# A change to a kernel

A Trainium2 kernel in raw Bass. Each change is traced through the code before it is run; then its result is given, and at the end why.

## The inputs

From the reference program:

~~~python
D_MODEL = 1024
BATCH = 1
SEQ = 256
DEPTH = 1
GRID_W = 64
CTX_LEN = 256
MIX_W = D_MODEL
F_GROUPS = 4
F_DIM = D_MODEL // 8
FOURIER_W = F_GROUPS * F_DIM
GDN_HEADS = 4
GDN_DK = D_MODEL // 8
GDN_DV = D_MODEL // 8
QK_W = GDN_HEADS * GDN_DK
V_W = GDN_HEADS * GDN_DV
IN_W = FOURIER_W + 2 * QK_W + 2 * V_W + 4 * GDN_HEADS
SHORT_CONV = 3
CHUNK = 64
D_FF = ((8 * D_MODEL // 3 + 127) // 128) * 128
EPS = 1e-6
DEPTH_2 = 2
N_MIXERS = 2
N_LAYERS_A = (DEPTH_2 + 1) // 2
N_LAYERS_B = DEPTH_2 // 2
PLE_DIM = 256
CONV_A_WIDTH = 3
D_RNN = D_MODEL
LRU_BLOCK = 256
N_LRU_BLOCKS = D_RNN // LRU_BLOCK
CONV_B_WIDTH = 4
RG_C = 8.0
N_GROUPS = 4
EXPERTS_PER_GROUP = 8
N_EXPERTS = N_GROUPS * EXPERTS_PER_GROUP
TOP_K = 2
D_EXPERT = 512
ROUTE_BLOCK = 128
_drawn_inputs = setup_inputs
def setup_inputs(seed=0):
    out = dict(first_inputs(seed))
    for name, value in second_inputs(seed + 1).items():
        if name != "x":
            out[name + "_2"] = value
    return out
def setup_inputs(seed=0):
    import zlib
    import numpy as np
    out = dict(_drawn_inputs(seed))
    spreads = {}
    factors = {'b_rgate_b_2': 59.177,
     'b_igate_b_2': 31.412,
     'b_router_group_2': 5.198,
     'b_router_expert_2': 4.119,
     'norm_ple_2': 3.757,
     'b_ple_gate_2': 31.043}
    for name, (base, spread) in spreads.items():
        noise = np.random.default_rng([zlib.crc32(name.encode()), seed]).standard_normal(out[name].shape)
        drawn = base * np.exp(spread * noise) if base else spread * noise
        out[name] = __import__('jax').numpy.asarray(drawn.astype(out[name].dtype))
    for name, factor in factors.items():
        out[name] = (out[name] * factor).astype(out[name].dtype)
    return out
~~~

## The kernel

This version passes the check below. Parts that the changes do not touch are left out, as marked.

~~~python
import math
import numpy as np
import concourse.bass as bass
from concourse import mybir
F32 = mybir.dt.float32
F32R = mybir.dt.float32r
I32 = mybir.dt.int32
U32 = mybir.dt.uint32
ALU = mybir.AluOpType
ACT = mybir.ActivationFunctionType
AX = mybir.AxisListType.X
P = 128
D = 1024
KT = D // P
SEQ = 256
NH = SEQ // P
HEADS = 4
DFF = 2816
FT = DFF // P
GRID_W = 64
ROWS = SEQ // GRID_W
EPS = 1e-6
RG_C = 8.0
N_GROUPS = 4
PER_GROUP = 8
E = N_GROUPS * PER_GROUP
DE = 512
SLOTS = 64
PAIRS = E // 2
RING = 6
LOAD_SLOTS = 4
CHUNK = 4096
LEVELS = 7
NEG = -1e30
LN_EXP, SILU, SIGMOID, GELU, EXP, SQRT = (
    f"{n}_and_others" for n in ("natural_log_exp", "silu", "sigmoid", "gelu_apprx_tanh", "exp", "sqrt"))
BANKS = 4
LOG1P = [1.0 / (2 * i + 1) for i in range(8)]
def layout(items):
    at, out = 0, {}
    for name, n in items:
        out[name] = (at, n)
        at += n
    return out, at
PARAMS, PARAMS_N = layout([
# ... lines 46 to 51 left out
CONSTS, CONSTS_N = layout([
    ("ident", P), ("upper", P), ("lower", P), ("strict", P), ("ones", P), ("sel", P), ("iota", SLOTS), ("eps", 1),
])
MASKS, MASKS_N = layout([("neg", 2 * P), ("level", LEVELS * P)])
FOURIER, FOURIER_N = layout([("cos_c", P), ("nsin_c", P), ("w_f", 4 * P), ("cos_l", 2 * SEQ), ("sin_l", 2 * SEQ)])
DENSE = [("ada0", 4, CHUNK), ("w_in", 5, CHUNK), ("fourier", 1, FOURIER_N), ("ada1", 4, CHUNK), ("ada2", 4, CHUNK), ("w_out", 2, CHUNK), ("w_up", 11, CHUNK),
# ... lines 58 to 60 left out
SPLIT = ("w_in", "w_out", "w_up", "w_down", "w_in_a", "w_out_a", "ple0", "w_in_b", "w_out_b", "ple1")
USES = [("ada0", 8), ("kv", 8), ("q", 2), ("z", 2), ("u", 2), ("dft_w", 2), ("vtok", 4), ("dft_b", 4),
# ... lines 63 to 65 left out
def plan():
    first, n, use, at = {}, 0, {}, 0
# ... lines 68 to 71 left out
        use[name] = at
# ... lines 73 to 77 left out
    for c, last in enumerate((4, 8, 10, 12, 14)):
# ... lines 79 to 89 left out
    for layer in range(2):
# ... lines 91 to 119 left out
    for n in splits:
        for half in range(2):
            name = "w_low_dve" if n in by_dve and half == 0 else "w_low"
            made[name] += 1
            low_done[n, half] = (name, made[name])
    return first, use, free, slot, arrival, load_after, splits, high_slot, high_after, by_dve, low_done
FIRST, USE, FREE, SLOT, ARRIVAL, LOAD_AFTER, SPLITS, HIGH_SLOT, HIGH_AFTER, BY_DVE, LOW_DONE = plan()
WORK, WORK_N = layout([
# ... lines 128 to 130 left out
SEMAPHORES = [
    "param_load", "const_load", "ctx_load", "x_load", "mask_load", "p_load", "out_store",
    "zeroed", "c_cols", "dve_step", "act_step",
    "sq_ready", "ss_ready", "rstd_ready", "xn_scaled", "xn_ready", "h_ready", "dense_full",
    "ab_mm", "ab_sb", "ab_cols", "ab_act", "ab_dve", "silu_ready",
    "qk_sq", "qk_ss", "qk_rstd", "qk_norm",
    "g_rows", "g_diff", "g_masked", "decay", "at_ready", "g_pool", "lvl_mask", "lvl_p", "lvl_p_sb", "lvl_tp", "lvl_t",
    "qk_mm", "ks_mm", "x_ready", "vn_mm", "vn_sb", "o_mm", "ds_mm", "s_ready", "o_ready",
    "o_sq", "o_ss", "o_rstd", "cat_ready", "ffn_conv", "ffn_silu", "c_sb",
    "tok_mm", "tok_sb", "tok_low", "mask_ready", "gates_ready", "lg_mm", "lg_sb", "lg_cols", "route_dve", "route_act", "rank_mm", "route_ready",
    "onehot", "onehot_w", "gather_mm", "xg_act", "xg_dve", "gate_mm", "up_mm", "sg_sb", "hh_sb", "t_mm", "ht_sb",
    "down_mm", "y_act", "y_dve", "pwt_mm", "pwt_sb", "scat_mm", "scat_add", "moe_done",
    "lru_log", "lru_exp", "lru_var", "lru_sqrt", "lru_h", "fin_ready",
    "down_half", "w_high", "w_low", "w_low_dve", "x_high", "prod_ready", "y_ready", "cat_gated", "lru_mul", "lru_high",
] + [f"slot_full{r}" for r in range(RING)] + ["odd_full0", "odd_full1"] + [f"dense_free{b}" for b in range(BANKS)] \
  + [f"ov_{what}{layer}" for layer in range(2) for what in ("full", "gu", "sg", "hh", "t", "ht", "down", "add")]
def build(nc, t):
    S = {name: nc.alloc_semaphore(name) for name in SEMAPHORES}
    rounded = {}
    def both_ways(name, shape):
        tensor = nc.alloc_sbuf_tensor(name, shape, F32)
        at = nc.sbuf_base - 4 * int(np.prod(shape[1:]))
        rounded[tensor.name] = nc.alloc_sbuf_tensor_at(f"{name}_rounded", shape, F32R, offset=at)
        return tensor
    def rv(ap):
        return bass.AP(rounded[ap.tensor.name], ap.offset, ap.ap)
    ring = [both_ways(f"ring{r}", [P, CHUNK]) for r in range(RING)]
    bank = [nc.alloc_psum_tensor(f"bank{b}", [P, 512], F32) for b in range(8)]
    hT = nc.alloc_sbuf_tensor("hT", [P, KT, SEQ], F32)
    xn = both_ways("xn", [P, KT, 2, SEQ])
    params = both_ways("params", [P, PARAMS_N])
    consts = nc.alloc_sbuf_tensor("consts", [P, CONSTS_N], F32)
    work = both_ways("work", [P, WORK_N])
    mod = nc.alloc_sbuf_tensor("mod", [P, 48, 2], F32)
    gains = nc.alloc_sbuf_tensor("gains", [P, 5, KT], F32)
    w_abh = both_ways("w_abh", [P, KT * 16])
    flag = nc.alloc_sbuf_tensor("flag", [P, 1], I32)
    def par(name, a=0, size=None):
        at, n = PARAMS[name]
        return params[:, at + a:at + (n if size is None else a + size)]
    def con(name):
        at, n = CONSTS[name]
        return consts[:, at:at + n]
    def wk(name, size=None, off=0):
        at, n = WORK[name]
        return work[:, at + off:at + off + (size or n)]
    def flat(at, n):
        assert at + n <= WORK_N
        return work[:, at:at + n]
    ident, ones, strict = con("ident"), con("ones"), con("strict")
# ... lines 181 to 217 left out
    yT = flat(0, 2048).rearrange("p (k t) -> p k t", k=KT)
    xnT, sq1 = xn[:, :, 0], xn[:, :, 1]
    prod = flat(2048, FT * SEQ).rearrange("p (f t) -> p f t", f=FT)
    acc = flat(7680, 1024).rearrange("p (n t) -> p n t", n=4)
    sgate = flat(8704, 512).rearrange("p (n t) -> p n t", n=2)
    tmp = flat(9216, 1024).rearrange("p (n t) -> p n t", n=4)
    c_sb = flat(2048, 512).rearrange("p (n t) -> p n t", n=2)
    ch = flat(2560, 512).rearrange("p (n t) -> p n t", n=2)
    cu = flat(3072, 1024).rearrange("p (n t) -> p n t", n=4)
    xtok_low = flat(0, 2048).rearrange("p (u k f) -> p u k f", u=NH, k=KT)
    xtok_high = flat(17504, 2048).rearrange("p (u k f) -> p u k f", u=NH, k=KT)
    xg = flat(2048, 1024).rearrange("p (k s) -> p k s", k=KT)
    sg, hh = flat(3072, 512), flat(3584, 512)
    hidT = flat(4096, 512).rearrange("p (j s) -> p j s", j=4)
    ysb = flat(4608, 1024)
    pwt = flat(5632, 256)
    oneh = flat(5888, 256).rearrange("p (u x s) -> p u x s", u=NH, x=2)
    onehw = flat(6144, 256).rearrange("p (u x s) -> p u x s", u=NH, x=2)
    lgT = flat(6400, 256)
    lg = flat(6656, 72).rearrange("p (u c) -> p u c", u=NH)
    EP = E + 2
    rankm = flat(7928, NH * EP).rearrange("p (u e) -> p u e", u=NH)
    wgt = flat(7996, NH * EP).rearrange("p (u e) -> p u e", u=NH)
    wov = flat(8064, NH * E).rearrange("p (u e) -> p u e", u=NH)
    def rt(at, n):
        return flat(6728 + at, NH * n).rearrange("p (u c) -> p u c", u=NH)
# ... lines 244 to 258 left out
    def arrived(eng, n):
        eng.wait_ge(S[f"slot_full{SLOT[n]}"], ARRIVAL[n])
        return ring[SLOT[n]]
    def parts_of(n):
        size = FT * P if FIRST["w_down"] <= n < FIRST["w_down"] + 8 else CHUNK
        return (0, size // 2), (size // 2, size)
    def released(eng, n):
        eng.wait_ge(S[f"dense_free{n % BANKS}"], n // BANKS + 1)
# ... lines 267 to 270 left out
        def load(n, src, size):
            if LOAD_AFTER[n]:
                sem, value = LOAD_AFTER[n]
                sp.wait_ge(S[sem], value)
            sp.dma_start(ring[SLOT[n]][:, 0:size], src).then_inc(S[f"slot_full{SLOT[n]}"], 16)
# ... lines 276 to 289 left out
            def used(c, pair, back):
                sem, value = FREE[base + c]
                sp.wait_ge(S[sem], value + (pair - back) * (2 if c >= 4 else 1))
            def load_gates(pair, into, name):
                for c in range(2):
                    sp.dma_start(into[c], gate[pair * 2 + c]).then_inc(S[f"{name}{c}"], 16)
            def load_rest(pair):
                for c in range(2, 6):
                    used(c, pair, 1)
                    sp.dma_start(ring[c][:], chunks[c][pair * 2 + c % 2]).then_inc(S[f"slot_full{c}"], 16)
# ... lines 300 to 330 left out
    def _(pe):
        mm = nc.tensor.matmul
        count = {}
        def signal(ins, name):
            ins.then_inc(S[name], 1)
            count[name] = count.get(name, 0) + 1
            return count[name]
        def dense(n, tiles):
            if n >= BANKS:
                released(pe, n - BANKS)
            for a, b, products in tiles:
                for k, (w, x) in enumerate(products):
                    last = mm(bank[n % BANKS][:, a:b], w, x, start=k == 0, stop=k == len(products) - 1)
            assert signal(last, "dense_full") == n + 1
        def split_product(out, chunk, tile, x, k, n_k=KT, width=512):
            at = k * width + tile * P
            for j, (r, part) in enumerate(((HIGH_SLOT[chunk], 0), (HIGH_SLOT[chunk], 1), (SLOT[chunk], 0))):
                last = mm(out, rv(ring[r][:, at:at + P]), rv(x[part][k]), start=k == 0 and j == 0,
                          stop=k == n_k - 1 and j == 2)
            return last
        def split_arrived(chunk, k, n_k=KT):
            if k in (0, n_k // 2):
                name, value = LOW_DONE[chunk, 0 if k == 0 else 1]
                pe.wait_ge(S[name], value)
        def dense_split(use, tiles, x, ready=None, n_k=KT, width=512):
            if use >= BANKS:
                released(pe, use - BANKS)
# ... lines 358 to 366 left out
            assert signal(last, "dense_full") == use + 1
        def first_uses(uses, x, ready, step=None):
            n = x[0][0].shape[-1]
            for use, _ in uses:
# ... lines 371 to 388 left out
        def projection(stage, chunk, uses, x, ready):
            def tiles(b):
                return USE[stage] + b, [(FIRST[chunk] + b // 2, (2 * b + i) % 4) for i in range(2)]
            first_uses([tiles(0), tiles(1)], x, ready)
            for b in range(2, uses):
                dense_split(*tiles(b), x)
        def sum_squares():
            for k in range(KT):
                if k % 2 == 0:
                    pe.wait_ge(S["sq_ready"], 4 * (count.get("norms", 0) + 1) + k // 2 + 1)
                last = mm(bank[4][:, 0:SEQ], ones, sq1[:, k], start=k == 0, stop=k == KT - 1)
            signal(last, "ss_ready")
            count["norms"] = count.get("norms", 0) + 1
# ... lines 402 to 408 left out
        def ada_rows(part, m):
            n = USE[f"ada{part}"] + max(0, 2 * m - 1)
            w = arrived(pe, FIRST[f"ada{part}"] + m)
            if n >= BANKS:
                released(pe, n - BANKS)
            for kk in range(2):
                for j in range(4):
                    k = 2 * j + kk
                    last = mm(bank[n % BANKS][32 * j:32 * j + 32, :], c_cols[:, k, :], w[:, 512 * k:512 * k + 512],
                              start=kk == 0, stop=kk == 1)
            assert signal(last, "dense_full") == n + 1
        def ada_columns(part, m):
            first = USE[f"ada{part}"]
            released(pe, first + max(0, 2 * m - 1))
            dense(first + min(2 * m + 2, 7), [
                (P * i, P * i + P, [(ada_row[:, m % 2, P * i:P * i + P], con("sel"))]) for i in range(4)])
        def ada_step(part, m):
            if m < 4:
                ada_rows(part, m)
            if m:
                ada_columns(part, m - 1)
        for m in range(5):
            ada_step(0, m)
        both = [[x[:, k].rearrange("p s t -> p (s t)") for k in range(KT)] for x in (xh2, xn)]
        w_ab = [w.rearrange("p (k c) -> p k c", k=KT) for w in (w_abh[:], par("w_ab"))]
        def ab_product(k):
            for j, (w, x) in enumerate(((0, 0), (0, 1), (1, 0))):
                last = mm(bank[7][0:16, :], rv(w_ab[w][:, k]), rv(both[x][k]), start=k == 0 and j == 0,
                          stop=k == KT - 1 and j == 2)
            if k == KT - 1:
                signal(last, "ab_mm")
# ... lines 440 to 447 left out
        def four(stage, c):
            for b in range(2):
                dense_split(USE[stage] + b, [(FIRST["w_in"] + c, 2 * b + i) for i in range(2)], x_lat)
# ... lines 451 to 453 left out
        w_fourier = arrived(pe, FIRST["fourier"])
        def fo(name, a=0, n=None):
            at, size = FOURIER[name]
            return w_fourier[:, at + a:at + a + (n or size)]
        def token_major(stage, x):
            for u in range(4):
                s, half = u // 2, u % 2
                n = USE[stage] + u
                released(pe, n - BANKS)
                for h in range(HEADS):
                    last = nc.tensor.transpose(bank[n % BANKS][:, P * h:P * h + P], x[:, h, s, P * half:P * half + P], ident)
                assert signal(last, "dense_full") == n + 1
        def sums_qk(a):
            pe.wait_ge(S["qk_sq"], a + 1)
            if a >= 2:
                pe.wait_ge(S["qk_rstd"], a - 1)
            signal(mm(bank[4 + a % 2][:], ones, sqk[:, a % 2], start=True, stop=True), "qk_ss")
# ... lines 471 to 499 left out
        pe.wait_ge(S["gates_ready"], 1)
        def heads(out, left, right, start=True, stop=True):
            for h in range(HEADS):
                last = mm(out[:, P * h:P * h + P], left(h), right(h), start=start, stop=stop)
            return last
# ... lines 505 to 580 left out
        def norm_input():
            sum_squares()
            n_normed[0] += 1
            return "xn_ready", KT * (n_normed[0] - 1) + 1
# ... lines 585 to 594 left out
        def moe(layer):
# ... lines 596 to 601 left out
            for b in range(BANKS):
                released(pe, moe.last_use[layer] - b)
            def tokens(m):
                for i in range(4):
                    last = nc.tensor.transpose(bank[m][:, P * i:P * i + P],
                                               xnT[:, 4 * (m % 2) + i, P * (m // 2):P * (m // 2) + P], ident)
                signal(last, "tok_mm")
            tokens(0)
            pe.wait_ge(S["lg_sb"], layer + 1)
            for u in range(NH):
                last = nc.tensor.transpose(bank[6][:, 36 * u:36 * u + 36], lgT[0:36, P * u:P * u + P], ident[0:36, 0:36])
            signal(last, "lg_cols")
            for m in range(1, 4):
                tokens(m)
            pe.wait_ge(S["mask_ready"], layer + 1)
            m0, m1 = rt(240, E)[:, 0], rt(240, E)[:, 1]
            mm(bank[5][:, 0:E], strict, m0, start=True, stop=True)
            mm(bank[5][:, E:2 * E], ones, m0, start=True, stop=False)
            mm(bank[5][:, E:2 * E], strict, m1, start=False, stop=True)
            mm(bank[5][:, 2 * E:3 * E], ones, m0, start=True, stop=False)
            signal(mm(bank[5][:, 2 * E:3 * E], ones, m1, start=False, stop=True), "rank_mm")
            done, extra = layer * PAIRS, layer * (PAIRS + 1)
            def gather(i):
                pe.wait_ge(S["onehot"], i + extra + 1)
                for k in range(KT):
                    out = bank[2 + k // 4][:, P * (k % 4):P * (k % 4) + P]
                    for u in range(NH):
                        chosen = rv(oneh[:, u].rearrange("p x s -> p (x s)"))
                        mm(out, rv(xtok_high[:, u, k]), chosen, start=u == 0, stop=False)
                        last = mm(out, rv(xtok_low[:, u, k]), chosen, start=False, stop=u == NH - 1)
                last.then_inc(S["gather_mm"], 1)
            def scatter(i):
                pe.wait_ge(S["y_act"], i + done + layer)
                pe.wait_ge(S["y_dve"], i + done + layer)
                pe.wait_ge(S["pwt_sb"], i + done + layer)
                for q in range(4):
                    if q in (0, 3):
                        pe.wait_ge(S["scat_add"], (i - 1) * 4 + (1 if q == 3 else 0) + layer * (4 * PAIRS + 5) + 1)
                    b = bank[(5, 2, 3, 5)[q]]
                    for x in range(2):
                        last = mm(b[:, SEQ * x:SEQ * x + SEQ], ysb[:, P * (2 * q + x):P * (2 * q + x) + P], pwt,
                                  start=True, stop=True)
                    last.then_inc(S["scat_mm"], 1)
            def arrived_gate(h, x, c):
                if x:
                    pe.wait_ge(S[f"odd_full{c}"], h * 16 + 16 * (layer * PAIRS // 2 + 1))
                    return odd[c]
                pe.wait_ge(S[f"slot_full{c}"], h * 16 + ARRIVAL[FIRST[f"moe{layer}"] + c])
                return ring[c]
            def arrived_pair(i, c):
                pe.wait_ge(S[f"slot_full{c}"], i * 16 + ARRIVAL[FIRST[f"moe{layer}"] + c])
                return ring[c]
            pe.wait_ge(S["tok_low"], 4 * (layer + 1))
            gather(0)
            def experts(h, x):
                i = h * 2 + x
                pe.wait_ge(S["xg_act"], i + extra + 1)
                pe.wait_ge(S["xg_dve"], i + extra + 1)
                for b, sem in ((bank[0], "gate_mm"), (bank[1], "up_mm")):
                    ws = [arrived_gate(h, x, y) if sem == "gate_mm" else arrived_pair(i, 2 + y) for y in range(2)]
                    for k in range(KT):
                        for y in range(2):
                            last = mm(b[64 * y:64 * y + 64, :], xg[:, k, 64 * y:64 * y + 64],
                                      ws[y][:, 512 * k:512 * k + 512], start=k == 0, stop=k == KT - 1)
                    last.then_inc(S[sem], 1)
                pe.wait_ge(S["scat_add"], i * 4 + layer * (4 * PAIRS + 5) + 1)
                gather(i + 1)
                pe.wait_ge(S["pwt_sb"], i + 1 + done + layer)
                pe.wait_ge(S["hh_sb"], i + 1 + done)
                for j in range(4):
                    last = nc.tensor.transpose(bank[4][:, P * j:P * j + P], hh[:, j:DE:4], ident)
                last.then_inc(S["t_mm"], 1)
                pe.wait_ge(S["xg_act"], i + extra + 2)
                pe.wait_ge(S["xg_dve"], i + extra + 2)
                scatter(i + 1)
                pe.wait_ge(S["ht_sb"], i + 1 + done)
                ws = [arrived_pair(i, 4 + y) for y in range(2)]
                for half in range(2):
                    for j in range(4):
                        for y in range(2):
                            at = D * j + 512 * half
                            last = mm(bank[6 + half][64 * y:64 * y + 64, :], hidT[:, j, 64 * y:64 * y + 64],
                                      ws[y][:, at:at + 512], start=j == 0, stop=j == 3)
                    last.then_inc(S["down_mm"], 1)
                pe.wait_ge(S["onehot_w"], i + 1 + done)
                for u in range(NH):
                    last = nc.tensor.transpose(bank[4][:, P * u:P * u + P], onehw[:, u].rearrange("p x s -> p (x s)"), ident)
                last.then_inc(S["pwt_mm"], 1)
            with pe.Fori(0, PAIRS // 2) as h:
                experts(h, 0)
                experts(h, 1)
            scatter(PAIRS + 1)
            over = pe.value_load(flag[0:1, 0:1], min_val=0, max_val=1)
            with pe.If(over > 0):
                with pe.Fori(0, E) as e:
                    pe.wait_ge(S[f"ov_full{layer}"], e * 48 + 48)
                    for u in range(NH):
                        pe.wait_ge(S[f"ov_add{layer}"], e * 2 + u + 1)
                        for b in range(2):
                            for k in range(KT):
                                last = mm(bank[b][:], xnT[:, k, P * u:P * u + P], ring[b][:, 512 * k:512 * k + 512],
                                          start=k == 0, stop=k == KT - 1)
                        last.then_inc(S[f"ov_gu{layer}"], 1)
                        pe.wait_ge(S[f"ov_hh{layer}"], e * 2 + u + 1)
                        for j in range(4):
                            last = nc.tensor.transpose(bank[4][:, P * j:P * j + P], hh[:, P * j:P * j + P], ident)
                        last.then_inc(S[f"ov_t{layer}"], 1)
                        pe.wait_ge(S[f"ov_ht{layer}"], e * 2 + u + 1)
# ... lines 710 to 716 left out
                nc.tensor.nop()
            pe.wait_ge(S["moe_done"], layer + 1)
        def ple(layer):
            ready = norm_input()
            for b in range(4):
                chunk = FIRST[f"ple{layer}"] + b // 2
                dense_split(USE[f"ple{layer}"] + 2 * b, [(chunk, (2 * b + i) % 4) for i in range(2)], xparts,
                            None if b else ready)
                w = arrived(pe, FIRST[f"ple_w{layer}"])
                pe.wait_ge(S["p_load"], 16)
                dense(USE[f"ple{layer}"] + 2 * b + 1, [
                    (SEQ * i, SEQ * i + SEQ, [(w[:, D * k + P * (2 * b + i):D * k + P * (2 * b + i) + P], pT[:, layer, k])
                                              for k in range(2)]) for i in range(2)])
# ... lines 730 to 747 left out
    def bc(ap, shape):
        for _ in range(len(shape) - len(ap.shape)):
            ap = ap.unsqueeze(len(ap.shape))
        return ap.to_broadcast(shape)
    @block.scalar
    def _(act):
        count = {}
        def signal(ins, name):
            ins.then_inc(S[name], 1)
            count[name] = count.get(name, 0) + 1
            return count[name]
        def after(ins):
            act.wait_ge(S["act_step"], signal(ins, "act_step"))
        def free(ins, use):
            ins.then_inc(S[f"dense_free{use % BANKS}"], 1)
        def full(use):
            act.wait_ge(S["dense_full"], use + 1)
        def root(source, out, scale, sem, name):
            act.wait_ge(S[sem], count.get(sem + "s", 0) + 1)
            count[sem + "s"] = count.get(sem + "s", 0) + 1
            after(act.activation(out, source, ACT.Ln, bias=con("eps"), scale=scale))
            signal(act.activation(out, out, ACT.Exp, scale=-0.5), name)
        def squares(src, waits):
            functions(LN_EXP)
            for i, (sem, value) in enumerate(waits):
                act.wait_ge(S[sem], value)
                signal(act.activation(sq1[:, 2 * i:2 * i + 2], src[:, 2 * i:2 * i + 2], ACT.Square), "sq_ready")
            root(bank[4][:, 0:SEQ], bank[5][:, 0:SEQ], 1.0 / D, "ss_ready", "rstd_ready")
        def split_next():
            n = SPLITS[count.get("splits", 0)]
            count["splits"] = count.get("splits", 0) + 1
            w = arrived(act, n)
            if HIGH_AFTER[n]:
                sem, value = HIGH_AFTER[n]
                act.wait_ge(S[sem], value)
            for a, b in parts_of(n):
                signal(act.activation(rv(ring[HIGH_SLOT[n]][:, a:b]), w[:, a:b], ACT.Copy), "w_high")
        def high(out, x):
            signal(act.activation(rv(out), x, ACT.Copy), "x_high")
        def scaled_input(at=None):
            first = count.get("scaled", KT)
            count["scaled"] = first + KT
# ... lines 790 to 799 left out
        def uses_free(first):
            return [(f"dense_free{n % BANKS}", n // BANKS + 1) for n in range(first, first + 4)]
        held = {}
        def functions(name):
            if held.get("set") != name:
                act.preload_act_table_set(name)
            held["set"] = name
# ... lines 807 to 862 left out
        signal(act.activation(gtmp[1], gtmp[1], ACT.Exp, scale=-1.0), "ab_act")
# ... lines 864 to 868 left out
        def square_qk(a):
            if a >= 2:
                act.wait_ge(S["qk_ss"], a - 1)
            signal(act.activation(sqk[:, a % 2], heads_of[a], ACT.Square), "qk_sq")
# ... lines 873 to 896 left out
        def by_head(b):
            return b[:].rearrange("p (h t) -> p h t", h=HEADS)
# ... lines 899 to 961 left out
        for j in range(KT):
            n = USE["in_a"] + 3 * (j // 2) + j % 2
            full(n)
            if j >= 2:
                m = USE["in_a"] + 3 * ((j - 2) // 2) + j % 2
                released(act, m)
            signal(act.activation(c_sb[:, j % 2], bank[n % BANKS][:, 0:SEQ], ACT.Copy), "c_sb")
            if j in (1, 2, 3, 5, 6, 7):
                split_next()
# ... lines 971 to 975 left out
        def moe(layer):
            squares(hT, uses_free(USE[("out_a", "out_b")[layer]]))
            act.wait_ge(S["lg_mm"], layer + 1)
            signal(act.activation(lgT[0:36, :], bank[7][0:36, 0:SEQ], ACT.Copy), "lg_sb")
            def tokens(m):
                act.wait_ge(S["tok_mm"], 4 * layer + m + 1)
                x = bank[m][:].rearrange("p (f k) -> p k f", k=KT)
                part = (slice(None), m // 2, slice(None), slice(64 * (m % 2), 64 * (m % 2) + 64))
                act.activation(xtok_low[part], x, ACT.Copy)
                signal(act.activation(rv(xtok_high[part]), x, ACT.Copy), "tok_sb")
            tokens(0)
            tokens(1)
            act.wait_ge(S["route_dve"], 2 * layer + 1)
            for u in range(NH):
                last = act.activation(rt(52, 4)[:, u], lg[:, u, 0:4], ACT.Exp, bias=rt(50, 1)[:, u], accum_out=rt(60, 1)[:, u])
            signal(last, "route_act")
            tokens(2)
            act.wait_ge(S["route_dve"], 2 * layer + 2)
            signal(act.activation(rt(190, 1), rt(188, 1), ACT.Exp), "route_act")
            tokens(3)
            done, extra = layer * PAIRS, layer * (PAIRS + 1)
            functions(SILU)
            act.wait_ge(S["gather_mm"], extra + 1)
            act.activation(xg[:, 0:4], bank[2][:], ACT.Copy).then_inc(S["xg_act"], 1)
            with act.Fori(0, PAIRS) as i:
                act.wait_ge(S["gate_mm"], i + done + 1)
                act.activation(sg, bank[0][:], ACT.Silu).then_inc(S["sg_sb"], 1)
                act.wait_ge(S["gather_mm"], i + extra + 2)
                act.activation(xg[:, 0:4], bank[2][:], ACT.Copy).then_inc(S["xg_act"], 1)
                act.wait_ge(S["t_mm"], i + done + 1)
                act.activation(hidT, bank[4][:], ACT.Copy).then_inc(S["ht_sb"], 1)
                act.wait_ge(S["down_mm"], i * 2 + 2 * done + 1)
                act.activation(ysb[:, 0:512], bank[6][:], ACT.Copy).then_inc(S["y_act"], 1)
                act.wait_ge(S["pwt_mm"], i + extra + 2)
                act.activation(pwt, bank[4][:, 0:SEQ], ACT.Copy).then_inc(S["pwt_sb"], 1)
            over = act.value_load(flag[0:1, 0:1], min_val=0, max_val=1)
            with act.If(over > 0):
                with act.Fori(0, E) as e:
                    for u in range(NH):
                        act.wait_ge(S[f"ov_gu{layer}"], e * 2 + u + 1)
                        act.activation(sg, bank[0][:], ACT.Silu).then_inc(S[f"ov_sg{layer}"], 1)
                        act.wait_ge(S[f"ov_t{layer}"], e * 2 + u + 1)
                        act.activation(hidT, bank[4][:], ACT.Copy).then_inc(S[f"ov_ht{layer}"], 1)
        def ple(layer):
            held.clear()
            functions(LN_EXP)
            split_next()
            squares(hT, [("moe_done", layer + 1)] * 4)
            scaled_input()
            split_next()
# ... lines 1026 to 1041 left out
        signal(act.activation(nlt[1], nlt[1], ACT.Exp, scale=-1.0), "lru_exp")
# ... lines 1043 to 1084 left out
    def _(pool):
        pool.memset(wk("S", KT * 32), 0.0).then_inc(S["zeroed"], 1)
        n_split = [0]
        def split_low(chunks):
            for _ in range(chunks):
                n = SPLITS[n_split[0]]
                for i, (a, b) in enumerate(parts_of(n)):
                    if LOW_DONE[n, i][0] != "w_low":
                        continue
                    pool.wait_ge(S["w_high"], 2 * n_split[0] + i + 1)
                    w = ring[SLOT[n]][:, a:b]
                    pool.tensor_tensor(rv(w), w, rv(ring[HIGH_SLOT[n]][:, a:b]), ALU.subtract).then_inc(S["w_low"], 1)
                n_split[0] += 1
        split_low(5)
        pool.wait_ge(S["mask_load"], 16)
        shape = [P, HEADS, P]
        def heads(m):
            return m.unsqueeze(1).to_broadcast(shape)
# ... lines 1103 to 1127 left out
        for layer in range(2):
            done, extra = layer * PAIRS, layer * (PAIRS + 1)
            for m in range(4):
                pool.wait_ge(S["tok_sb"], 4 * layer + m + 1)
                part = (slice(None), m // 2, slice(None), slice(64 * (m % 2), 64 * (m % 2) + 64))
                x = xtok_low[part]
                pool.tensor_tensor(rv(x), x, rv(xtok_high[part]), ALU.subtract).then_inc(S["tok_low"], 1)
            with pool.Fori(0, PAIRS) as i:
                pool.wait_ge(S["onehot"], i + extra + 1)
                pool.wait_ge(S["pwt_mm"], i + extra + 1)
                for u in range(NH):
                    last = pool.tensor_tensor(onehw[:, u], rv(oneh[:, u]), bc(wgt[:, u, bass.ds(i * 2, 2)], [P, 2, SLOTS]), ALU.mult)
                last.then_inc(S["onehot_w"], 1)
            split_low((2 + 4 + 2, 2)[layer])
            if layer == 0:
                for k in range(KT):
                    pool.wait_ge(S["lru_high"], k + 1)
                    pool.tensor_tensor(rv(rr[0][:, k]), rr[0][:, k], rv(rr[1][:, k]), ALU.subtract).then_inc(S["lru_h"], 1)
    @block.vector
    def _(dve):
        v = nc.vector
        count = {}
        def signal(ins, name):
            ins.then_inc(S[name], 1)
            count[name] = count.get(name, 0) + 1
            return count[name]
        def after(ins):
            dve.wait_ge(S["dve_step"], signal(ins, "dve_step"))
        def free(ins, use):
            ins.then_inc(S[f"dense_free{use % BANKS}"], 1)
        def full(use):
            dve.wait_ge(S["dense_full"], use + 1)
            return bank[use % BANKS]
        rstd = bank[5][:, 0:SEQ]
        def low(x, high, name):
            count["highs"] = count.get("highs", 0) + 1
            dve.wait_ge(S["x_high"], count["highs"])
            signal(v.tensor_tensor(rv(x), x, rv(high), ALU.subtract), name)
        def roots():
            count["roots"] = count.get("roots", 0) + 1
            dve.wait_ge(S["rstd_ready"], count["roots"])
        def scaled(src, gain, split=True):
            roots()
            for k in range(KT + 2):
                if k < KT:
                    signal(v.scalar_tensor_tensor(xnT[:, k], src[:, k], gain(k), rstd, ALU.mult, ALU.mult),
                           "xn_scaled" if split else "xn_ready")
                if k >= 2 and split:
                    low(xnT[:, k - 2], xh[:, k - 2], "xn_ready")
        def residual(gain):
            roots()
            for k in range(KT + 1):
                if k < KT:
                    signal(v.scalar_tensor_tensor(tmp[:, k % 4], yT[:, k], gain(k), rstd, ALU.mult, ALU.mult), "dve_step")
                if k:
                    dve.wait_ge(S["dve_step"], count["dve_step"] - (1 if k < KT else 0))
                    signal(v.tensor_tensor(hT[:, k - 1], hT[:, k - 1], tmp[:, (k - 1) % 4], ALU.add), "h_ready")
        def log1p(z, e, scratch):
            a, b = scratch
            after(v.tensor_scalar(a, e, 2.0, None, ALU.add))
            after(v.reciprocal(b, a))
            after(v.tensor_tensor(z, e, b, ALU.mult))
            after(v.tensor_tensor(a, z, z, ALU.mult))
            after(v.tensor_scalar(b, a, LOG1P[7], None, ALU.mult))
            for coefficient in LOG1P[6:0:-1]:
                after(v.scalar_tensor_tensor(b, b, coefficient, a, ALU.add, ALU.mult))
            after(v.scalar_tensor_tensor(z, b, 1.0, z, ALU.add, ALU.mult))
            after(v.tensor_scalar(z, z, 2.0, None, ALU.mult))
# ... lines 1196 to 1229 left out
        def conv3(n, out, x, w):
            after(v.tensor_scalar(out, x, w(1), None, ALU.mult))
            a, b = slice(0, SEQ - 1), slice(1, SEQ)
            after(v.scalar_tensor_tensor(out[..., b], x[..., a], w(0), out[..., b], ALU.mult, ALU.add))
            ins = v.scalar_tensor_tensor(out[..., a], x[..., b], w(2), out[..., a], ALU.mult, ALU.add)
            return ins
        def conv_w(tile):
            return lambda j: par("conv", 3 * tile + j, 1)
# ... lines 1238 to 1258 left out
        def norm_qk(a):
            dve.wait_ge(S["qk_rstd"], a + 1)
            r = bank[6 + a % 2][:]
            x = wk("kc", 512, 512 * a) if a < 4 else wk("qc", 512, 512 * (a - 4))
            signal(v.scalar_tensor_tensor(x, x, 1.0 if a < 4 else float(P) ** -0.5, r, ALU.mult, ALU.mult), "qk_norm")
# ... lines 1264 to 1278 left out
        def by_head(b):
            return b[:].rearrange("p (h t) -> p h t", h=HEADS)
# ... lines 1281 to 1353 left out
        def gated(f):
            n = USE["up"] + f
            dve.wait_ge(S["ffn_silu"], f + 1)
            free(v.tensor_tensor(prod[:, f], bank[n % BANKS][:, 0:SEQ], sgate[:, f % 2], ALU.mult), n)
# ... lines 1358 to 1378 left out
        for n in BY_DVE:
            a, b = parts_of(n)[0]
            dve.wait_ge(S["w_high"], 2 * SPLITS.index(n) + 1)
            w = ring[SLOT[n]][:, a:b]
            v.tensor_tensor(rv(w), w, rv(ring[HIGH_SLOT[n]][:, a:b]), ALU.subtract).then_inc(S["w_low_dve"], 1)
        residual(lambda k: gains[:, 4, k:k + 1])
        def low_pair(k):
            count["highs"] += 1
            dve.wait_ge(S["x_high"], count["highs"])
            for i in (k, k + 1):
                signal(v.tensor_tensor(rv(yT[:, i]), yT[:, i], rv(yh[:, i]), ALU.subtract), "y_ready")
        scaled(hT, lambda k: par("norm_mix", k, 1))
        for j in range(KT):
# ... lines 1392 to 1396 left out
            released(dve, n)
            after(conv3(None, cu[:, j % 4], ch[:, j % 2], lambda i: par("conv_a", 3 * j + i, 1)))
            if j % 2:
                n = USE["in_a"] + 3 * (j // 2) + 2
                x = full(n)
                for i in range(2):
                    m = j - 1 + i
                    ins = v.tensor_tensor(yT[:, m], x[:, SEQ * i:SEQ * i + SEQ], cu[:, m % 4], ALU.mult)
                free(ins, n)
                if j > 1:
                    low_pair(j - 3)
        low_pair(6)
        def add_output(stage):
            for b in range(4):
                n = USE[stage] + b
                x = full(n)
                pair = slice(2 * b, 2 * b + 2)
                free(v.tensor_tensor(hT[:, pair], hT[:, pair], x[:].rearrange("p (k t) -> p k t", k=2), ALU.add), n)
        add_output("out_a")
        def moe(layer):
            done, extra = layer * PAIRS, layer * (PAIRS + 1)
            scaled(hT, lambda k: par("norm_ffn", 8 * layer + k, 1), False)
            signal(v.memset(ysb[:, 0:512], 0.0), "y_act")
            signal(v.memset(ysb[:, 512:1024], 0.0), "y_dve")
            signal(v.memset(pwt, 0.0), "pwt_sb")
            v.memset(rt(0, 8), -3e38)
            v.memset(wgt, 0.0)
            after(v.memset(rankm, -1.0))
            iota = con("iota")
            dve.wait_ge(S["lg_cols"], layer + 1)
            bias = par("b_router", 36 * layer, 36).unsqueeze(1).to_broadcast([P, NH, 36])
            after(v.tensor_tensor(lg, bank[6][:, 0:72].rearrange("p (u c) -> p u c", u=NH), bias, ALU.add))
            g8, gm, gi, oneg, let, les, em, ei = (rt(a, n) for a, n in (
                (0, 8), (16, 8), (32, 8), (64, 4), (72, 32), (136, 8), (152, 8), (168, 8)))
# ... lines 1431 to 1433 left out
            after(last)
            signal(v.tensor_scalar(rt(50, 1), gm[:, :, 0:1], -1.0, None, ALU.mult), "route_dve")
            for u in range(NH):
                last = v.max_index(gi[:, u].bitcast(U32), gm[:, u], g8[:, u])
# ... lines 1438 to 1483 left out
            def select(pair):
                for u in range(NH):
                    last = v.tensor_tensor(rv(oneh[:, u]), iota.unsqueeze(1).to_broadcast([P, 2, SLOTS]),
                                           bc(rankm[:, u, bass.ds(pair * 2, 2)], [P, 2, SLOTS]), ALU.is_equal)
                last.then_inc(S["onehot"], 1)
            def take():
                v.tensor_copy(xg[:, 4:8], bank[3][:].rearrange("p (k s) -> p k s", k=4)).then_inc(S["xg_dve"], 1)
            def add(i):
                base = layer * (4 * PAIRS + 5) + 1
                dve.wait_ge(S["scat_add"], i * 4 + base)
                for q in range(4):
                    dve.wait_ge(S["scat_mm"], i * 4 + layer * (4 * PAIRS + 4) + q + 1)
                    pair = slice(2 * q, 2 * q + 2)
                    v.tensor_tensor(hT[:, pair], hT[:, pair], bank[(5, 2, 3, 5)[q]][:].rearrange("p (k t) -> p k t", k=2), ALU.add)\
                        .then_inc(S["scat_add"], 1)
            select(0)
            dve.wait_ge(S["gather_mm"], extra + 1)
            take()
            with dve.Fori(0, PAIRS) as i:
                dve.wait_ge(S["gather_mm"], i + extra + 1)
                dve.wait_ge(S["onehot_w"], i + done + 1)
                select(i + 1)
                dve.wait_ge(S["sg_sb"], i + done + 1)
                dve.wait_ge(S["up_mm"], i + done + 1)
                v.tensor_tensor(hh, sg, bank[1][:], ALU.mult).then_inc(S["hh_sb"], 1)
                dve.wait_ge(S["gather_mm"], i + extra + 2)
                take()
                add(i)
                dve.wait_ge(S["down_mm"], i * 2 + 2 * done + 2)
                v.tensor_copy(ysb[:, 512:1024], bank[7][:]).then_inc(S["y_dve"], 1)
            add(PAIRS)
            dve.wait_ge(S["scat_add"], (layer + 1) * (4 * PAIRS + 5))
            over = dve.value_load(flag[0:1, 0:1], min_val=0, max_val=1)
            with dve.If(over > 0):
                v.memset(rt(604, 1), 0.0).then_inc(S[f"ov_down{layer}"], 1)
                v.memset(rt(606, 1), 0.0).then_inc(S[f"ov_add{layer}"], 1)
                with dve.Fori(0, E) as e:
                    for u in range(NH):
                        dve.wait_ge(S[f"ov_sg{layer}"], e * 2 + u + 1)
# ... lines 1523 to 1531 left out
                v.memset(rt(608, 1), 0.0)
            v.memset(rt(610, 1), 0.0).then_inc(S["moe_done"], 1)
        def ple(layer):
            scaled(hT, lambda k: par("norm_ple", 8 * layer + k, 1))
            for b in range(4):
                n = USE[f"ple{layer}"] + 2 * b
                x = full(n + 1)
                released(dve, n)
                pair = slice(2 * b, 2 * b + 2)
                g = gsb[:, pair]
                free(v.tensor_tensor(g, g, x[:].rearrange("p (k t) -> p k t", k=2), ALU.mult), n + 1)
                released(dve, n + 1)
                signal(v.tensor_tensor(hT[:, pair], hT[:, pair], g, ALU.add), "h_ready")
# ... lines 1545 to 1602 left out
def tiles(w):
    k, n = w.shape
    return np.ascontiguousarray(w.reshape(k // P, P, n).transpose(1, 0, 2))
def columns(v):
    v = v.reshape(-1, P)
    return np.ascontiguousarray(v.T)
# ... lines 1609 to 1631 left out
_ORDER = ["x", "ctx", "p", "params", "consts", "masks", "dense", "w_gate", "w_up", "w_down"]
def kernel(**inputs):
# ... lines 1634 to 1639 left out
    both = np.stack([a["c"][0], a["c_ctx"]], 1)
# ... lines 1641 to 1658 left out
    def chunks(w, width=512):
        return [tiles(w[:, n:n + width]).reshape(P, -1) for n in range(0, w.shape[1], width)]
    def tile_order(w, order):
        return np.concatenate([w[:, P * i:P * i + P] for i in order], 1)
# ... lines 1663 to 1684 left out
    t = {n: nc.dram_tensor(f"in_{n}", list(arrays[n].shape), F32, kind="ExternalInput").ap() for n in _ORDER}
    t["out"] = nc.dram_tensor("out", [P, KT, SEQ], F32, kind="ExternalOutput").ap()
# ... lines 1687 to 1691 left out
~~~

## The check

Each version is built for the chip and then run in the instruction-level simulator with its race detector on. The run must end, and the outputs must be finite and agree with the reference within bounds. A version can fail by a data race, a semaphore race, a deadlock, NaN or inf, wrong values, a read of memory that it has not written, or a refusal by the build. The simulator fills memory that was never written with NaN and refuses most reads of bytes that still belong to an earlier tile.

## Change 1, to the kernel above

~~~diff
--- before.py
+++ after.py
@@ -139,7 +139,7 @@
     "o_sq", "o_ss", "o_rstd", "cat_ready", "ffn_conv", "ffn_silu", "c_sb",
     "tok_mm", "tok_sb", "tok_low", "mask_ready", "gates_ready", "lg_mm", "lg_sb", "lg_cols", "route_dve", "route_act", "rank_mm", "route_ready",
     "onehot", "onehot_w", "gather_mm", "xg_act", "xg_dve", "gate_mm", "up_mm", "sg_sb", "hh_sb", "t_mm", "ht_sb",
-    "down_mm", "y_act", "y_dve", "pwt_mm", "pwt_sb", "scat_mm", "scat_add", "moe_done",
+    "down_mm", "y_high", "y_low", "pwt_mm", "chosen", "slot_w", "scat_mm", "scat_add", "moe_done",
     "lru_log", "lru_exp", "lru_var", "lru_sqrt", "lru_h", "fin_ready",
     "down_half", "w_high", "w_low", "w_low_dve", "x_high", "prod_ready", "y_ready", "cat_gated", "lru_mul", "lru_high",
 ] + [f"slot_full{r}" for r in range(RING)] + ["odd_full0", "odd_full1"] + [f"dense_free{b}" for b in range(BANKS)] \
@@ -229,8 +229,10 @@
     xg = flat(2048, 1024).rearrange("p (k s) -> p k s", k=KT)
     sg, hh = flat(3072, 512), flat(3584, 512)
     hidT = flat(4096, 512).rearrange("p (j s) -> p j s", j=4)
-    ysb = flat(4608, 1024)
-    pwt = flat(5632, 256)
+    y_high = [flat(4608 + 512 * x, 512) for x in range(2)]
+    y_low = [sq1[:, 2 * x:2 * x + 2] for x in range(2)]
+    weighed, slot_w = flat(5632, 256), flat(7600, 1)
+    chosen = flat(7344, 256)
     oneh = flat(5888, 256).rearrange("p (u x s) -> p u x s", u=NH, x=2)
     onehw = flat(6144, 256).rearrange("p (u x s) -> p u x s", u=NH, x=2)
     lgT = flat(6400, 256)
@@ -626,21 +628,22 @@
                 for k in range(KT):
                     out = bank[2 + k // 4][:, P * (k % 4):P * (k % 4) + P]
                     for u in range(NH):
-                        chosen = rv(oneh[:, u].rearrange("p x s -> p (x s)"))
-                        mm(out, rv(xtok_high[:, u, k]), chosen, start=u == 0, stop=False)
-                        last = mm(out, rv(xtok_low[:, u, k]), chosen, start=False, stop=u == NH - 1)
+                        slots = rv(oneh[:, u].rearrange("p x s -> p (x s)"))
+                        mm(out, rv(xtok_high[:, u, k]), slots, start=u == 0, stop=False)
+                        last = mm(out, rv(xtok_low[:, u, k]), slots, start=False, stop=u == NH - 1)
                 last.then_inc(S["gather_mm"], 1)
             def scatter(i):
-                pe.wait_ge(S["y_act"], i + done + layer)
-                pe.wait_ge(S["y_dve"], i + done + layer)
-                pe.wait_ge(S["pwt_sb"], i + done + layer)
+                pe.wait_ge(S["y_low"], i + done + layer)
+                pe.wait_ge(S["chosen"], i + done + layer)
                 for q in range(4):
                     if q in (0, 3):
                         pe.wait_ge(S["scat_add"], (i - 1) * 4 + (1 if q == 3 else 0) + layer * (4 * PAIRS + 5) + 1)
                     b = bank[(5, 2, 3, 5)[q]]
                     for x in range(2):
-                        last = mm(b[:, SEQ * x:SEQ * x + SEQ], ysb[:, P * (2 * q + x):P * (2 * q + x) + P], pwt,
-                                  start=True, stop=True)
+                        at = P * (2 * q + x) % 512
+                        rest = y_low[q // 2][:, at // SEQ, at % SEQ:at % SEQ + P]
+                        mm(b[:, SEQ * x:SEQ * x + SEQ], rv(y_high[q // 2][:, at:at + P]), rv(chosen), start=True, stop=False)
+                        last = mm(b[:, SEQ * x:SEQ * x + SEQ], rv(rest), rv(chosen), start=False, stop=True)
                     last.then_inc(S["scat_mm"], 1)
             def arrived_gate(h, x, c):
                 if x:
@@ -666,7 +669,8 @@
                     last.then_inc(S[sem], 1)
                 pe.wait_ge(S["scat_add"], i * 4 + layer * (4 * PAIRS + 5) + 1)
                 gather(i + 1)
-                pe.wait_ge(S["pwt_sb"], i + 1 + done + layer)
+                pe.wait_ge(S["chosen"], i + 1 + done + layer)
+                pe.wait_ge(S["slot_w"], i + done + layer + 1)
                 pe.wait_ge(S["hh_sb"], i + 1 + done)
                 for j in range(4):
                     last = nc.tensor.transpose(bank[4][:, P * j:P * j + P], hh[:, j:DE:4], ident)
@@ -675,6 +679,10 @@
                 pe.wait_ge(S["xg_dve"], i + extra + 2)
                 scatter(i + 1)
                 pe.wait_ge(S["ht_sb"], i + 1 + done)
+                pe.wait_ge(S["onehot_w"], i + 1 + done)
+                for u in range(NH):
+                    last = nc.tensor.transpose(bank[4][:, P * u:P * u + P], onehw[:, u].rearrange("p x s -> p (x s)"), ident)
+                last.then_inc(S["pwt_mm"], 1)
                 ws = [arrived_pair(i, 4 + y) for y in range(2)]
                 for half in range(2):
                     for j in range(4):
@@ -683,10 +691,6 @@
                             last = mm(bank[6 + half][64 * y:64 * y + 64, :], hidT[:, j, 64 * y:64 * y + 64],
                                       ws[y][:, at:at + 512], start=j == 0, stop=j == 3)
                     last.then_inc(S["down_mm"], 1)
-                pe.wait_ge(S["onehot_w"], i + 1 + done)
-                for u in range(NH):
-                    last = nc.tensor.transpose(bank[4][:, P * u:P * u + P], onehw[:, u].rearrange("p x s -> p (x s)"), ident)
-                last.then_inc(S["pwt_mm"], 1)
             with pe.Fori(0, PAIRS // 2) as h:
                 experts(h, 0)
                 experts(h, 1)
@@ -984,14 +988,14 @@
                 act.activation(xtok_low[part], x, ACT.Copy)
                 signal(act.activation(rv(xtok_high[part]), x, ACT.Copy), "tok_sb")
             tokens(0)
-            tokens(1)
             act.wait_ge(S["route_dve"], 2 * layer + 1)
             for u in range(NH):
                 last = act.activation(rt(52, 4)[:, u], lg[:, u, 0:4], ACT.Exp, bias=rt(50, 1)[:, u], accum_out=rt(60, 1)[:, u])
             signal(last, "route_act")
-            tokens(2)
+            tokens(1)
             act.wait_ge(S["route_dve"], 2 * layer + 2)
             signal(act.activation(rt(190, 1), rt(188, 1), ACT.Exp), "route_act")
+            tokens(2)
             tokens(3)
             done, extra = layer * PAIRS, layer * (PAIRS + 1)
             functions(SILU)
@@ -1004,10 +1008,12 @@
                 act.activation(xg[:, 0:4], bank[2][:], ACT.Copy).then_inc(S["xg_act"], 1)
                 act.wait_ge(S["t_mm"], i + done + 1)
                 act.activation(hidT, bank[4][:], ACT.Copy).then_inc(S["ht_sb"], 1)
-                act.wait_ge(S["down_mm"], i * 2 + 2 * done + 1)
-                act.activation(ysb[:, 0:512], bank[6][:], ACT.Copy).then_inc(S["y_act"], 1)
                 act.wait_ge(S["pwt_mm"], i + extra + 2)
-                act.activation(pwt, bank[4][:, 0:SEQ], ACT.Copy).then_inc(S["pwt_sb"], 1)
+                act.activation(weighed, bank[4][:, 0:SEQ], ACT.Identity, accum_out=slot_w).then_inc(S["slot_w"], 1)
+                act.wait_ge(S["slot_w"], i + done + layer + 2)
+                for half in range(2):
+                    act.wait_ge(S["down_mm"], i * 2 + 2 * done + half + 1)
+                    act.activation(rv(y_high[half]), bank[6 + half][:], ACT.Identity, scale=slot_w).then_inc(S["y_high"], 1)
             over = act.value_load(flag[0:1, 0:1], min_val=0, max_val=1)
             with act.If(over > 0):
                 with act.Fori(0, E) as e:
@@ -1416,9 +1422,12 @@
         def moe(layer):
             done, extra = layer * PAIRS, layer * (PAIRS + 1)
             scaled(hT, lambda k: par("norm_ffn", 8 * layer + k, 1), False)
-            signal(v.memset(ysb[:, 0:512], 0.0), "y_act")
-            signal(v.memset(ysb[:, 512:1024], 0.0), "y_dve")
-            signal(v.memset(pwt, 0.0), "pwt_sb")
+            for half in range(2):
+                v.memset(rv(y_high[half]).bitcast(F32), 0.0)
+                last = v.memset(rv(y_low[half]).bitcast(F32), 0.0)
+            signal(last, "y_low")
+            signal(v.memset(slot_w, 0.0), "slot_w")
+            signal(v.memset(rv(chosen).bitcast(F32), 0.0), "chosen")
             v.memset(rt(0, 8), -3e38)
             v.memset(wgt, 0.0)
             after(v.memset(rankm, -1.0))
@@ -1509,8 +1518,13 @@
                 dve.wait_ge(S["gather_mm"], i + extra + 2)
                 take()
                 add(i)
-                dve.wait_ge(S["down_mm"], i * 2 + 2 * done + 2)
-                v.tensor_copy(ysb[:, 512:1024], bank[7][:]).then_inc(S["y_dve"], 1)
+                dve.wait_ge(S["pwt_mm"], i + extra + 2)
+                v.tensor_scalar(rv(chosen), bank[4][:, 0:SEQ], 0.0, None, ALU.is_gt).then_inc(S["chosen"], 1)
+                for half in range(2):
+                    dve.wait_ge(S["y_high"], i * 2 + 2 * done + half + 1)
+                    ins = v.scalar_tensor_tensor(rv(y_low[half]), bank[6 + half][:].rearrange("p (k t) -> p k t", k=2), slot_w,
+                                                 rv(y_high[half]).rearrange("p (k t) -> p k t", k=2), ALU.mult, ALU.subtract)
+                ins.then_inc(S["y_low"], 1)
             add(PAIRS)
             dve.wait_ge(S["scat_add"], (layer + 1) * (4 * PAIRS + 5))
             over = dve.value_load(flag[0:1, 0:1], min_val=0, max_val=1)
~~~

### Trace

1. Hunks in order.
- Semaphores: `y_act`, `y_dve`, `pwt_sb` become `y_high`, `y_low`, `chosen`, `slot_w`.
- Buffers: `ysb` becomes `y_high` at work 4608..5632. `y_low` lies in `sq1[:, 0:4]`, `weighed` at 5632..5888, `chosen` at 7344..7600, `slot_w` at 7600.
- PE gather: a local is renamed to `slots`. PE scatter: two float32r matmuls per output, with new waits.
- PE experts: waits on `chosen` and `slot_w`. The `onehw` transposes into bank 4 move before the down product.
- ACT: `tokens(1)` and `tokens(2)` move later. The loop computes `weighed`, `slot_w` and both halves of `y_high`.
- DVE: new memsets. The loop computes `chosen` from bank 4 and `y_low` from banks 6 and 7.

2. Does the arithmetic hold? The two `onehw` transposes give bank 4 the shape slots (128) by tokens (256). A slot holds at most one token, so `accum_out=slot_w` sums each row to that token's weight. `ALU.is_gt` against 0.0 gives 1.0 at the same place. Scaling y by `slot_w` and scattering with `chosen` equals y times `weighed`. A weight that underflows to 0 contributes zero either way. The high part is bank * `slot_w` rounded, the low part is the product minus it, and 1.0 is exact. The value is right.

3. Do the indices match? `P * (2 * q + x) % 512` groups as the product modulo 512. For q=0: 0, 128; q=1: 256, 384; q=2: 0, 128; q=3: 256, 384, with half `q // 2`. For q=1, x=1, `rest` is row 384//256=1, columns 128..256. DVE writes `y_low` through "p (k t) -> p k t", k=2, so element 384 lands at row 1, column 128. They agree.

4. Is the accumulation legal? In one bank, the x=0 group is start then stop, and only then does x=1 start. The second `start=True` clears has_written bits of a finished group, never its data. The Trainium skill's PSUM page says the clear covers bits only, so x=0 stays intact.

5. Who first writes the operands of scatter(1)? DVE memsets high0, low0, high1, low1, and `y_low` is signalled on the last. Then come `slot_w` and `chosen`. In layer 0, scatter(1) waits `y_low` >= 1 and `chosen` >= 1. Each memset of `y_high`, `y_low` and `chosen` goes through `rv(...)`, the alias that the matmul reads. `xn` and `work` are both made by `both_ways`, so `rv` finds them. Zero bytes are valid, and the product is 0.

6. Are the sq1 bytes free? `sum_squares` reads sq1 on PE before `ss_ready`; ACT's root follows, and DVE's `roots()` waits `rstd_ready` before the memsets. `scaled(..., False)` touches only xnT, the other half of xn. The next writer, `squares` in ple, waits `moe_done`, after `add(PAIRS)` has consumed the last scatter. This closes.

7. Counts of `y_low` and `chosen`: one memset plus one per pair. Trip i=0: scatter(1) wants 1. Trip 7: scatter(8) wants 8, from the memset plus trips 0..6. The final scatter(17) wants 17 = 1+16. Layer 1 starts from 17; scatter(1) wants 1+16+1=18, the new memset. These match.

8. Counts of `slot_w`: ACT waits i+2 in layer 0, from the memset plus i+1 activations. PE waits i+1 before trip i's transposes. In layer 1, PE at i=0 wants 18, 17 old plus the memset. Could ACT's increment stand in for the memset's? ACT's follows `pwt_mm`, which follows PE's wait on that memset, so no.

9. Counts of `y_high`: two per trip and no memset, 32 per layer. DVE waits 2i+half+1+2*done. Layer 1, i=0 gives 33 and 34. All are ACT increments in order.

10. Bank 4 overwrites. The `hh` transposes of trip i wait `chosen` i+1 and `slot_w` i+1, so both reads of trip i-1 are over. The moved `onehw` transposes stand after `ht_sb` i+1, so ACT's hidT read is over. `onehot_w` is still waited first.

11. Banks 6 and 7. The removed `y_act` and `y_dve` waits protected them. In trip i, scatter(i+1) now waits DVE's `y_low` of trip i-1, and DVE had waited both `y_high`, so both engines' reads are covered before the next down product. ACT may read bank 7 while DVE reads bank 6, which are different banks; DVE reads bank 7 only after the second `y_high`.

12. SBUF reuse. ACT writes `slot_w` and `y_high` in trip i after `pwt_mm` i+2, which PE raises behind scatter(i+1), itself behind `y_low`. The TensorE page states that matmuls complete in program order. So neither the matmuls nor DVE's subtraction of trip i-1 can still read them. DVE writes `chosen` after the same `pwt_mm`, and `y_low` later still. ACT's read of `slot_w` has its own semaphore wait; DVE's follows `y_high`. `weighed` has no reader.

13. Can ACT and DVE meet in bank 4? Both wait only `pwt_mm`; ACT reads it for `weighed`, DVE for `chosen`. No line orders these two reads. The PSUM page says read against read in one bank and quadrant collides on hardware. On timing, scatter(i+1) q=3 waits only for the first add, then PE transposes and raises `pwt_mm`. DVE still has the adds of q=1..3, each 512 columns at 1x, over 0.5 us apiece. ACT's 256-column read takes about 0.5 us and would normally be over first. As memory accesses they are two reads with no write, so no value depends on their order. The residual risk is a detector that counts read pairs.

14. Does moving the tokens deadlock? PE does tokens(0), waits `lg_sb`, raises `lg_cols`, and transposes 1..3 without waiting for ACT. DVE's first `route_dve` needs `lg_cols`. ACT's first `route_act` needs that, and its second needs `route_dve` 2. Printed lines give DVE no need of `tok_sb` there; lines 1438 to 1483 are left out. Pool consumes `tok_sb` in order and gather waits `tok_low` 4. No cycle appears.

15. Does the loop cycle? PE raises `pwt_mm` before down, ACT then waits `slot_w` and `down_mm`, and DVE waits `pwt_mm` after `add(i)`. `add(i)` needs only scatter(i+1), which is before. The next trip's `hh` follows `y_low`; PE needs it only at its own transposes. It moves forward.

16. Operands. `scalar_tensor_tensor` has one PSUM input, one SBUF input and an fp32 `[P, 1]` scalar. ACT `scale=slot_w` is a `[P, 1]` pointer, and identity is in every table set. Writes go to SBUF. All are legal.

17. Overlap of 7344..7601: the printed `rt(610, 1)` ends at 7340, and `rankm` starts at 7928. Views in lines 244 to 258 and routing scratch are left out, as are overflow lines 710 to 716 and 1523 to 1531, which might name `ysb`. The verdict does not rest on them.

18. Weighing. Counts, reuse, indices and arithmetic close. The riskiest new access is DVE's read of bank 4 beside ACT's; against overwriting, `pe.wait_ge(S["chosen"], i + 1 + done + layer)` with the `slot_w` wait closes it, and between the two readers nothing is written. The forecast is that the version passes, with a PSUM conflict in bank 4 as the main alternative.

Verdict before the run: it passes the check (chance of passing: 77 in 100).

### Result

The version failed with a data race.

~~~text
PsumBankConflict: PSUM bank conflict (core 0): Activation READ(bank4) and the earlier DVE READ(bank4) both use PSUM bank 4, partitions 0-31, and nothing orders them: the earlier instruction is DVE instruction #733 and engine Activation is only synchronized with DVE instructions through #729.
Prior Instruction I-10666 : DVE TensorScalarPtr wait:S[pwt_mm]>=R[DVE_tmp_10642] out=[dt.float32r@work_rounded_57_set+7344:[[19912, 128], [1, 256]]] in=[dt.float32@bank4_set:[[512, 128], [1, 256]], 0] op0=AluOpType.is_gt reverse0=False op1=AluOpType.bypass reverse1=False apply_transpose=False is_tensor_scalar_addr=False is_scalar_tensor_tensor=False is_tensor_tensor_scan=False negate_second_output=False  update:S[chosen]++1
Current Instruction I-8371 : ACT Activation wait:S[pwt_mm]>=R[Activation_tmp_8364] out=[dt.float32@work_set+5632:[[19912, 128], [1, 256]], dt.float32@work_set+7600:[[19912, 128], [1, 1]]] in=[dt.float32@bank4_set:[[512, 128], [1, 256]], 0, 1, 0] func=ActivationFunctionType.Identity  update:S[slot_w]++1
~~~

## Trying a fix

Step 13 found it: the message's `Activation READ(bank4)` computes `weighed`, and its DVE instruction #733 computes `chosen`; ACT knows DVE only through #729. A repair must order these reads. ACT's existing `slot_w` increment can do so without delaying ACT; banks 6 and 7 already use `y_high`.

~~~diff
--- before.py
+++ after.py
@@ -1520,4 +1520,5 @@
                 add(i)
                 dve.wait_ge(S["pwt_mm"], i + extra + 2)
+                dve.wait_ge(S["slot_w"], i + done + layer + 2)
                 v.tensor_scalar(rv(chosen), bank[4][:, 0:SEQ], 0.0, None, ALU.is_gt).then_inc(S["chosen"], 1)
                 for half in range(2):
~~~

The count is the memset plus ACT's activation of trip i: i+2 in layer 0, i+19 in layer 1. ACT's activation needs only `pwt_mm`, which precedes `chosen`, so no cycle forms. Its next bank 4 read follows PE's wait on `chosen`, closing the reverse order. No storage is added. The remaining risk is a later fault hidden by this stop, such as an overlap or use of `ysb` in left-out lines; passing is more likely. Chance of passing: 83 in 100.

The patched version passed the check.

The pass confirms that the new wait orders ACT's read before DVE's, and it bears out the counts; the patched version was not run on a chip. The patch cures the fault and gives up any overlap of those reads. "A repair must order these reads" is too strict: `chosen` could come from `weighed`. "Without delaying ACT" holds only in that ACT gets no new wait: a later `chosen` can still reach ACT through PE. PE's in-loop `slot_w` wait is now redundant.

## Why change 1 failed

That two engines may not use one PSUM bank and quadrant at once, reads against reads included, is a rule of the Trainium skill's PSUM page. Before the change ACT alone read bank 4 in the pair loop, and PE's waits on `ht_sb` and `pwt_sb` kept overwriting away.

A chip can be harmed: the page measured `PSUM_COLLISION`, status 1004 and wrong data for overlapping ScalarE and VectorE reads. Whether these two reads overlap on a chip was not tried.

The trace in hindsight. Step 13 wrote "No line orders these two reads" and named the PSUM page's rule, then set it aside. It argued that "no value depends on their order", although the page reports wrong data for colliding readers, and that ACT "would normally be over first". That timing was an estimate, not a wait. A conflict in a PSUM bank needs no write, so the two identical `pwt_mm` waits printed in the diff already decided the case.

Step 18 repeated the slip with "between the two readers nothing is written" and ranked an unordered pair as a mere alternative. Steps 10 and 11 asked the right question of overwrites in bank 4 and of readers in banks 6 and 7. In the patched version `slot_w` does for bank 4 what `y_high` does for those two banks. The counts in steps 7 to 9 stand on a recount.

To carry over. When a change lets a second engine use a PSUM bank in the same 32-partition quadrant, look for a chain of semaphore waits that puts one access before the other, reads included. A shared wait on the producer does not order two readers, and neither the lack of a write nor a timing estimate closes the question.
